# Attention and recurrence mixed, then product-key expert routing with gathered weights

A Trainium2 kernel in Tile, and a series of changes to it. Each change is traced through the code, then its result is given.

The kernel projects 256 tokens into attention and recurrent branches, mixes them with the residual in PSUM, normalises, and then routes each token to product-key experts. The PE multiplies operands that the ACT, vector and GpSimd engines split into high and low parts, and eight PSUM banks under the tag `ps` hold the accumulations. Generators such as `route()`, `scores` and `send` are interleaved with the weight stream by `tick`, which fixes the order in which their instructions are written. Routing scores, staged gates and gathered expert rows share five `row` slots, while the gates of one token half at a time sit in `Gs` and are sent to `Gd` by DMA. The framework derives semaphores and slot releases from that written order, and the set `done` holds back steps that need an earlier one.

## The inputs

The reference program's inputs, by name, type and shape:

~~~text
x: float32 [1, 256, 2048]
positions: int32 [1, 256]
w_in: float32 [1, 2048, 5120]
conv_w: float32 [1, 4, 1024]
conv_b: float32 [1, 1024]
rg_w_a: float32 [1, 8, 128, 128]
rg_b_a: float32 [1, 1024]
rg_w_x: float32 [1, 8, 128, 128]
rg_b_x: float32 [1, 1024]
lru_lambda: float32 [1, 1024]
gn_attn: float32 [1, 1024]
gn_rec: float32 [1, 1024]
w_out: float32 [1, 2048, 2048]
ln1_g: float32 [1, 2048]
ln1_b: float32 [1, 2048]
peer_wq: float32 [1, 2048, 2048]
peer_keys1: float32 [1, 128, 128]
peer_keys2: float32 [1, 128, 128]
peer_u: float32 [1, 16384, 2048]
peer_v: float32 [1, 16384, 2048]
ln2_g: float32 [1, 2048]
ln2_b: float32 [1, 2048]
~~~

## The kernel

This version passes the check below. Parts that the changes do not touch are left out, as marked.

~~~python
import math
from contextlib import ExitStack
import numpy as np
import concourse.bass as bass
import concourse.tile as tile
from concourse import mybir
from concourse._compat import with_exitstack
F32 = mybir.dt.float32
F32R = mybir.dt.float32r
F16 = mybir.dt.float16
I32 = mybir.dt.int32
U32 = mybir.dt.uint32
AF = mybir.ActivationFunctionType
ALU = mybir.AluOpType
AX = mybir.AxisListType
PSUM = bass.MemoryType.PSUM
P = 128
D = 2048
ND = D // P
T = 256
NT = T // P
H = 8
HD = 128
KTOP = 16
NK = 128
ALPHA = 2.0 ** 0.25
EPS = 1e-5
EPS_SCALED = EPS / math.sqrt(2.0)
MASK = -1e30
LOWEST = -3.0e38
CAND = [(a, b) for a in range(KTOP) for b in range(KTOP) if (a + 1) * (b + 1) <= KTOP]
NCAND = len(CAND)
CSEG = []
for _a in range(5):
    CSEG.append((sum((KTOP // (i + 1)) for i in range(_a)), _a, 1, KTOP // (_a + 1)))
CSEG.append((CSEG[-1][0] + CSEG[-1][3], 5, 3, 2))
CSEG.append((CSEG[-1][0] + 6, 8, 8, 1))
V_CONVW, V_CONVB, V_BA, V_BX, V_LAM, V_GNA, V_GNR, V_G1, V_B1 = 0, 32, 40, 48, 56, 64, 72, 80, 96
NVEC = 112
TWO_PI = 2.0 * math.pi
TURN_SCALE = float(np.nextafter(np.float32(TWO_PI), np.float32(0)))
PIECE_LOG = (20, 9, -2)
RND = 1.5 * 2.0 ** 23
GATE_SCALE = 2.0 ** 15
D0 = 48
LISTS = {"A": (0, D0, 28, 9, 38), "B": (D0, NK, 45, 16, 62)}
WQ_EVERY, WQ_TICK = 4, 2.0
U_EVERY, U_TICK, C_TICK, MIX_SPAN, M_EVERY, F_EVERY = 1000, 4.5, 2.6, 1.0, 1, 2
L_EVERY, L_TICK, M_TICK = 1000, 0.5, 2.0
STAGED = 80
CHOICE = [(0, None), (1, None), (2, 0), (3, 0), (2, 1), (3, 1)]
PRE, HOTS, ROWS = 0, 4, 5
RAWS, HIS, LOS = 4, 4, 3
SEND_RATE, SEND_RATE_1 = 1.2, 0.25
def _turn_parts(scale):
    f = (scale / TWO_PI) % 1.0
    if f > 0.5:
        f -= 1.0
    hi = round(f * 2.0 ** 12) / 2.0 ** 12
    mid = round((f - hi) * 2.0 ** 24) / 2.0 ** 24
    lo = f - hi - mid
    return hi, mid, lo
@with_exitstack
def hybrid_layer_kernel(ctx: ExitStack, tc: tile.TileContext, t):
    nc = tc.nc
    dve, act, pool, pe = nc.vector, nc.scalar, nc.gpsimd, nc.tensor
    const = ctx.enter_context(tc.tile_pool(name="const", bufs=1))
    big = ctx.enter_context(tc.tile_pool(name="big", bufs=1))
    stream = ctx.enter_context(tc.tile_pool(name="stream", bufs=3))
    psum = ctx.enter_context(tc.tile_pool(name="psum", bufs=8, space=PSUM))
    dram = ctx.enter_context(tc.tile_pool(name="dram", bufs=1, space=bass.MemoryType.DRAM))
    def bank(name):
        return psum.tile([P, 512], F32, tag="ps", name=name)
    sides = []
    def side(gen, rate=None):
        sides.append([gen, 0.0, rate])
    def tick(n=1.0):
        for s in list(sides):
            s[1] += n if s[2] is None else s[2]
            while s[1] > 0:
                c = next(s[0], None)
                if c is None:
                    sides.remove(s)
                    break
                s[1] -= c
    def flush():
        while sides:
            tick()
    def load(src):
        raw = stream.tile([P, 1024], F32, tag="raw", name="raw", bufs=RAWS)
        nc.sync.dma_start(raw, src)
        return raw
    def weights(src, eng=None):
        return split(load(src), eng)
    def split(raw, eng=None):
        hi = stream.tile([P, 1024], F32R, tag="hi", name="hi", bufs=HIS)
        lo = stream.tile([P, 1024], F32R, tag="lo", name="lo", bufs=LOS)
        act.copy(hi, raw)
        (eng or dve).tensor_sub(lo, raw, hi.bitcast(F32))
        return hi, lo
    def mm3(out, ah, al, bh, bl, start, stop):
        pe.matmul(out, ah, bh, start=start, stop=False)
        pe.matmul(out, al, bh, start=False, stop=False)
        pe.matmul(out, ah, bl, start=False, stop=stop)
    xhl = big.tile([P, ND, 2, T], F32R, tag="act", name="xhl")
    def load_x(u):
        raw = load(t["xT"][u])
        hi = xhl[:, 4 * u:4 * u + 4, 0, :]
        r3 = raw.rearrange("p (d t) -> p d t", d=4)
        act.copy(hi, r3)
        dve.tensor_sub(xhl[:, 4 * u:4 * u + 4, 1, :], r3, hi.bitcast(F32))
    front = ExitStack()
    misc = front.enter_context(tc.tile_pool(name="misc", bufs=1))
    small = front.enter_context(tc.tile_pool(name="small", bufs=2))
    fr = front.enter_context(tc.tile_pool(name="front", bufs=1))
    def f8(shape, name, dt=F32):
        return fr.tile(shape, dt, tag="f8", name=name, bufs=11)
    ident = const.tile([P, P], F32, name="ident")
    identr = const.tile([P, P], F32R, name="identr")
    vec = const.tile([P, NVEC], F32, name="vec")
    keysT = const.tile([P, 2, NK], F32, name="keysT")
    iota = const.tile([P, NK], F32, name="iota")
    pidx = const.tile([P, 1], F32, name="pidx")
    mult_c = misc.tile([P, 384], F32, name="mult_c")
    bias_c = misc.tile([P, 384], F32, name="bias_c")
    pos_i = misc.tile([P, NT], I32, name="pos_i")
    freq = misc.tile([P, 64], F32, name="freq")
    rope = misc.tile([P, 2, NT, 2, 2, 64], F32, name="rope")
    def setup():
# ... lines 130 to 142 left out
        pos_f = misc.tile([P, NT], F32, name="pos_f")
        dve.tensor_copy(pos_f, pos_i)
        RW = [P, NT, 64]
        ang, acc, piece, tr, rd, fine = (misc.tile(RW, F32, name=n) for n in
# ... lines 147 to 149 left out
        def wrap(x):
            dve.tensor_scalar(rd, x, RND, RND, op0=ALU.add, op1=ALU.subtract)
            dve.tensor_sub(x, x, rd)
        for j, lg in enumerate(PIECE_LOG):
# ... lines 154 to 157 left out
            dve.tensor_sub(ang, ang, piece)
            dst = acc if j == 0 else tr
            dve.tensor_scalar(dst, piece, hi * inv, None, op0=ALU.mult)
            wrap(dst)
            if j:
                dve.tensor_add(acc, acc, tr)
                dve.scalar_tensor_tensor(fine, piece, mid * inv, fine, op0=ALU.mult, op1=ALU.add)
            else:
                dve.tensor_scalar(fine, piece, mid * inv, None, op0=ALU.mult)
            dve.scalar_tensor_tensor(fine, piece, lo * inv, fine, op0=ALU.mult, op1=ALU.add)
# ... lines 168 to 179 left out
    def rsqrt(dst, src, scale, eps, post, pl, tag):
        w = list(src.shape)
        y = pl.tile(w, F32, tag=tag + "y", name="rs_y", bufs=1)
        q = pl.tile(w, F32, tag=tag + "q", name="rs_q", bufs=1)
        dve.tensor_scalar(y, src, scale, eps, op0=ALU.mult, op1=ALU.add)
        act.activation(q, y, AF.Sqrt, bias=0.0, scale=1.0)
        dve.reciprocal(dst, q)
        dve.tensor_tensor(q, dst, dst, op=ALU.mult)
        dve.tensor_tensor(q, q, y, op=ALU.mult)
        dve.tensor_scalar(q, q, -0.5 * post, 1.5 * post, op0=ALU.mult, op1=ALU.add)
        dve.tensor_tensor(dst, dst, q, op=ALU.mult)
# ... lines 191 to 193 left out
    def project(c, name):
        ps = [bank(f"{name}{i}") for i in range(NT)]
        for g in range(8):
            if c == 0 and g % 2 == 0:
                load_x(g // 2)
            wh, wl = weights(t["w_qkv"][c, g])
# ... lines 200 to 207 left out
    def rotate(ps, which, half):
# ... lines 209 to 211 left out
        for i in range(NT):
            src = ps[i].rearrange("p (h d) -> p h d", h=4)
            A = small.tile([P, 4, HD], F32, tag="ropeA", name="ropeA")
            B = small.tile([P, 4, HD], F32, tag="ropeB", name="ropeB", bufs=1)
# ... lines 216 to 224 left out
        for i in range(NT):
            tp = bank("rtp")
            for h in range(4):
                pe.transpose(tp[:, h * P:(h + 1) * P], rot[i][:, h, :], ident)
            act.copy(dst[:, :, i * P:(i + 1) * P], tp.rearrange("p (h d) -> p h d", h=4))
            yield 1
    PART = ((0, 128), (128, 384))
    def attend(half, ps):
        v = f8([P, NT, 512], f"v{half}")
        vn[half] = v
        for i in range(NT):
            act.copy(v[:, i, :], ps[i])
        yield 2
        qT, kT = qkT[0, half], qkT[1, half]
        for pair in range(2):
            hs = (2 * pair, 2 * pair + 1)
            scs = {}
            for h in hs:
                scs[h] = sc = bank("sc")
                pe.matmul(sc[:, 0:128], qT[:, h, 0:128], kT[:, h, 0:128], start=True, stop=True)
                pe.matmul(sc[:, 128:384], qT[:, h, 128:256], kT[:, h, :], start=True, stop=True)
            yield 1
            pr, dens = {}, {}
            for h in hs:
                sc = scs[h]
                s = small.tile([P, 384], F32, tag="s", name="s")
                mx = small.tile([P, NT], F32, tag="mx", name="mx")
                p = small.tile([P, 384], F32, tag="p", name="p")
                den = small.tile([P, NT], F32, tag="den", name="den")
                for i, (lo, hi) in enumerate(PART):
                    dve.tensor_tensor_reduce(out=s[:, lo:hi], in0=sc[:, lo:hi], in1=bias_c[:, lo:hi], scale=1.0,
                                             scalar=LOWEST, op0=ALU.add, op1=ALU.max, accum_out=mx[:, i:i + 1])
                nmx = small.tile([P, NT], F32, tag="nmx", name="nmx")
# ... lines 258 to 270 left out
            for h in hs:
# ... lines 272 to 274 left out
                pT[h] = small.tile([P, 384], F32, tag="pT", name="pT")
                act.copy(pT[h], tp[:, 0:384])
            yield 1
            for h in hs:
# ... lines 279 to 289 left out
    def attn_mix():
        ssq = misc.tile([P, NT], F32, name="ssq")
        ra = misc.tile([P, NT], F32, name="ra")
# ... lines 293 to 303 left out
        for i in range(NT):
            for q in range(2):
# ... lines 306 to 308 left out
                raw = small.tile([P, 4, P], F32, tag="ropeA", name="mraw")
                gn = vec[:, V_GNA + 4 * q:V_GNA + 4 * q + 4].unsqueeze(2).to_broadcast([P, 4, P])
                dve.tensor_tensor(raw, tp.rearrange("p (h t) -> p h t", h=4), gn, op=ALU.mult)
                hi = mixA[0][:, 4 * q:4 * q + 4, i * P:(i + 1) * P]
                act.copy(hi, raw)
                dve.tensor_sub(mixA[1][:, 4 * q:4 * q + 4, i * P:(i + 1) * P], raw, hi.bitcast(F32))
                yield 1
    sp2 = const.tile([P, 8], F32, name="sp2")
    sp4 = const.tile([P, 8], F32, name="sp4")
    hb = const.tile([P, 16], F32, name="hb")
    ones = const.tile([P, P], F32, name="ones")
    def decay():
        lam = vec[:, V_LAM:V_LAM + 8]
        e1, e2, e3 = (misc.tile([P, 8], F32, name=n) for n in ("e1", "e2", "e3"))
# ... lines 323 to 346 left out
    def pair(ps, wh, wl, sl, m, dt):
        if dt:
            pe.matmul(ps[:, 0:T], wl[:, sl], m[:, dt, 0, :], start=False, stop=False)
        pe.matmul(ps, wh[:, sl], m[:, dt].rearrange("p a t -> p (a t)"), start=dt == 0, stop=dt == ND - 1)
        if not dt:
            pe.matmul(ps[:, 0:T], wl[:, sl], m[:, dt, 0, :], start=False, stop=False)
    def fold(dst, ps, pl):
        tmp = pl.tile([P, T], F32, tag="fold", name="fold")
        act.copy(tmp, ps[:, T:2 * T])
        dve.tensor_tensor(dst, ps[:, 0:T], tmp, op=ALU.add)
    wg = f8([P, 2, 8, P], "wg")
    rg = {}
    def inputs_of(n, ps):
        xr = small.tile([P, T], F32, tag="xr", name="xr")
# ... lines 361 to 380 left out
        nt = small.tile([P, T], F32, tag="xr", name="nt")
# ... lines 382 to 395 left out
    def gate_of(n, ps):
        ge, rec, sqp = rg["ge"], rg["rec"], rg["sqp"]
        fold(ge[:, n, :], ps, small)
        act.activation(ge[:, n, :], ge[:, n, :], AF.Gelu_apprx_tanh, bias=0.0, scale=1.0)
        yield 1
        dve.tensor_tensor(rec[:, n, :], rec[:, n, :], ge[:, n, :], op=ALU.mult)
        act.activation(sqp[:, n, :], rec[:, n, :], AF.Square, bias=0.0, scale=1.0)
        yield 1
        if n == 7:
            yield from rec_mix()
    mixR = []
    def rec_mix():
# ... lines 408 to 411 left out
        rr = misc.tile([P, T], F32, name="rr")
        rsqrt(rr, ssp[:, 0:T], 1.0 / (H * HD), EPS, 1.0 / ALPHA, small, "rr")
        yield 1
        for n in range(8):
            dve.scalar_tensor_tensor(rec[:, n, :], rec[:, n, :], vec[:, V_GNR + n:V_GNR + n + 1], rr,
                                     op0=ALU.mult, op1=ALU.mult)
            act.copy(mixR[0][:, n, :], rec[:, n, :])
            dve.tensor_sub(mixR[1][:, n, :], rec[:, n, :], mixR[0][:, n, :].bitcast(F32))
            if n % 2:
                yield 1
    side(setup())
    def recur(ns):
        for n in ns:
            ps = bank("rec")
            for q in range(2):
                wh, wl = weights(t["w_rec"][n, q])
                for j in range(8):
                    pair(ps, wh, wl, slice(j * P, (j + 1) * P), xhl, 8 * q + j)
                tick()
            side(inputs_of(n, ps) if n < 8 else gate_of(n - 8, ps))
    for half in range(2):
        for which in range(2):
            ps = project(3 * half + which, "qk"[which])
            side(rotate(ps, which, half))
            if half == 0 and which == 1:
                nc.sync.dma_start(wg, t["w_gate"])
                side(decay())
        ps = project(3 * half + 2, "v")
        if half:
            def both(ps=ps):
                yield from attend(1, ps)
                yield from attn_mix()
            side(both())
        else:
            side(attend(0, ps))
            for k in ("xc", "tA", "tI", "dd", "rec"):
# ... lines 448 to 454 left out
    st = misc.tile([P, NT, 4, 6], F32, name="st")
    zp = {}
    def project_out(nch, part):
        if part == 0:
            zp[nch] = [bank(f"z{i}") for i in range(NT)]
        mix = mixA if part == 0 else mixR
        for g in range(4):
            wh, wl = weights(t["w_out"][nch, 4 * part + g])
            for i in range(NT):
                for j in range(2):
                    k = 2 * g + j
                    mm3(zp[nch][i], mix[0][:, k, i * P:(i + 1) * P], mix[1][:, k, i * P:(i + 1) * P],
                        wh[:, j * 512:(j + 1) * 512], wl[:, j * 512:(j + 1) * 512],
                        start=part == 0 and k == 0, stop=part == 1 and k == 7)
            tick()
        if part == 0:
            for i in range(NT):
                for j in range(4):
                    for hl in range(2):
                        pe.matmul(zp[nch][i][:, j * P:(j + 1) * P], xhl[:, 4 * nch + j, hl, i * P:(i + 1) * P],
                                  identr, start=False, stop=False)
    def evac_out(nch):
        for i in range(NT):
            dve.bn_stats(st[:, i, nch, :], zp[nch][i])
            act.copy(z[i][:, nch * 512:(nch + 1) * 512], zp[nch][i])
    project_out(0, 0)
    project_out(1, 0)
    flush()
    for nch in range(4):
        if nch >= 2:
            project_out(nch, 0)
        project_out(nch, 1)
        evac_out(nch)
    hT = big.tile([P, ND, 2, T], F32R, tag="act", name="hT")
    cf = []
    for i in range(NT):
        mv = small.tile([P, 2], F32, tag=f"mv{i}", name="mv")
        dve.bn_aggr(mv, st[:, i].rearrange("p a b -> p (a b)"))
        rs = small.tile([P, 1], F32, tag=f"rs{i}", name="rs")
        rsqrt(rs, mv[:, 1:2], 1.0, EPS_SCALED, 1.0, small, f"ln{i}")
        cf.append((mv[:, 0:1], rs))
    for q in range(4):
        for i in range(NT):
# ... lines 498 to 502 left out
            raw = small.tile([P, 4, P], F32, tag="ropeA", name="hraw")
            for j in range(4):
                dt = 4 * q + j
                act.activation(raw[:, j, :], tp[:, j * P:(j + 1) * P], AF.Identity,
                               bias=vec[:, V_B1 + dt:V_B1 + dt + 1], scale=vec[:, V_G1 + dt:V_G1 + dt + 1])
            hi = hT[:, 4 * q:4 * q + 4, 0, i * P:(i + 1) * P]
            dve.tensor_copy(hi, raw)
            dve.tensor_sub(hT[:, 4 * q:4 * q + 4, 1, i * P:(i + 1) * P], raw, hi.bitcast(F32))
    front.close()
    rt = ctx.enter_context(tc.tile_pool(name="route", bufs=1))
    gather = ctx.enter_context(tc.tile_pool(name="gather", bufs=ROWS))
    low = ExitStack()
    gpool = low.enter_context(tc.tile_pool(name="gpool", bufs=1))
    Gs = gpool.tile([P, NK, P], F32, name="Gs")
    Gd = dram.tile([NK, P, T], F32, name="Gd")
    sco = [gather.tile([P, 8, T], F32, tag="row", name=f"sco{x}") for x in range(2)]
    ex = gather.tile([P, 8, T], F32, tag="row", name="ex")
    ex = ex.rearrange("p a b -> p (a b)")[:, 0:6 * P].rearrange("p (i c h k) -> p i c h k", i=NT, c=3, h=H)
    slot = rt.tile([P, 2, T], F16, name="slot")
    gate = rt.tile([P, 2, T], F16, name="gate")
    irep = rt.tile([P, NK, 4], F16, name="irep")
    iotab = rt.tile([P, NK], F16, name="iotab")
    upper = rt.tile([P, NK], F32, name="upper")
    pick = rt.tile([P, 4, P], F16, name="pick")
    quarter = rt.tile([P, 1], F32, name="quarter")
    def tables():
        pool.iota(irep, pattern=[[1, NK], [0, 4]], base=0, channel_multiplier=0,
                  allow_small_or_imprecise_dtypes=True)
        pool.tensor_copy(iotab, iota)
        pool.affine_select(upper, ones, pattern=[[1, NK]], compare_op=ALU.is_gt, fill=0.0, base=0,
# ... lines 533 to 535 left out
        m32 = rt.tile([P, 4, 32], F32, tag="qf", name="m32")
        pool.iota(m32, pattern=[[0, 4], [1, 32]], base=0, channel_multiplier=0,
                  allow_small_or_imprecise_dtypes=True)
        for b in range(4):
            dve.tensor_scalar(pick[:, b, :], m32.rearrange("p a b -> p (a b)"), 32.0 * b, pidx, op0=ALU.add,
                              op1=ALU.is_equal)
        yield 1.5
    def top16(vals, idx, s):
        dve.max(vals[:, 0:8], s)
        dve.max_index(idx[:, 0:8], vals[:, 0:8], s)
        dve.match_replace(s, vals[:, 0:8], s, LOWEST)
        dve.max(vals[:, 8:16], s)
        dve.max_index(idx[:, 8:16], vals[:, 8:16], s)
    def scores(gq, ps):
        r0 = 4 * (gq % 2)
        for j in range(4):
            qf = rt.tile([P, T], F32, tag="qf", name="qf")
            fold(qf, ps[j], rt)
            yield 0.4
            if j % 2 == 0:
                sc = bank("ks")
            for i in range(NT):
                c0 = (2 * (j % 2) + i) * NK
                pe.matmul(sc[:, c0:c0 + NK], qf[:, i * P:(i + 1) * P], keysT[:, j % 2, :], start=True, stop=True)
            if j % 2:
                act.copy(sco[gq // 2][:, r0 + j - 1:r0 + j + 1, :], sc.rearrange("p (j k) -> p j k", j=2))
        ready.add(gq)
    def choose(gq, half=None):
        r0 = 4 * (gq % 2)
        tiles = range(NT) if half is None else [half]
        G4 = len(tiles) * 2
        vals = rt.tile([P, G4, 2, KTOP], F32, tag="vals", name="vals")
        idx = rt.tile([P, G4, 2, KTOP], U32, tag="idx", name="idx")
        for n, i in enumerate(tiles):
            for j in range(4):
                g4, f = 2 * n + j // 2, j % 2
                top16(vals[:, g4, f], idx[:, g4, f], sco[gq // 2][:, r0 + j, i * P:(i + 1) * P])
                yield 0.65
        idf = rt.tile([P, G4, 2, KTOP], F32, tag="idf", name="idf")
        dve.tensor_copy(idf, idx)
        dve.tensor_scalar(idf[:, :, 0, :], idf[:, :, 0, :], float(NK), None, op0=ALU.mult)
        cs = rt.tile([P, G4, NCAND], F32, tag="cs", name="cs")
        ce = rt.tile([P, G4, NCAND], F32, tag="ce", name="ce")
        for dst, src in ((cs, vals), (ce, idf)):
            for off, a0, na, nb in CSEG:
                dve.tensor_tensor(dst[:, :, off:off + na * nb].rearrange("p h (a b) -> p h a b", a=na),
                                  src[:, :, 0, a0:a0 + na].unsqueeze(3).to_broadcast([P, G4, na, nb]),
                                  src[:, :, 1, 0:nb].unsqueeze(2).to_broadcast([P, G4, na, nb]), op=ALU.add)
            yield 0.8
        top = rt.tile([P, G4, KTOP], F32, tag="top", name="top")
        pos = rt.tile([P, G4, KTOP], U32, tag="idx", name="pos")
        for g4 in range(G4):
            top16(top[:, g4], pos[:, g4], cs[:, g4])
            yield 0.55
        pf = rt.tile([P, G4, KTOP], F32, tag="vals", name="pf")
        dve.tensor_copy(pf, pos)
        gt = rt.tile([P, G4, KTOP], F32, tag="gt", name="gt")
        dve.tensor_tensor(gt, top, top[:, :, 0:1].to_broadcast([P, G4, KTOP]), op=ALU.subtract)
        act.activation(gt, gt, AF.Exp, bias=0.0, scale=1.0)
        eid = rt.tile([P, G4, KTOP], F32, tag="idf", name="eid")
        for g4 in range(G4):
            for s8 in range(0, KTOP, 4):
                shp = [P, 4, NCAND]
                eq = rt.tile(shp, F32, tag="eq", name="eq", bufs=2)
                dve.tensor_tensor(eq, iota[:, 0:NCAND].unsqueeze(1).to_broadcast(shp),
                                  pf[:, g4, s8:s8 + 4].unsqueeze(2).to_broadcast(shp), op=ALU.is_equal)
                dve.tensor_tensor(eq, eq, ce[:, g4, :].unsqueeze(1).to_broadcast(shp), op=ALU.mult)
                yield 0.55
                dve.tensor_reduce(eid[:, g4, s8:s8 + 4], eq, axis=AX.X, op=ALU.add)
                yield 0.28
        den = rt.tile([P, G4], F32, tag="gden", name="gden")
        dve.tensor_reduce(den, gt, axis=AX.X, op=ALU.add)
        dve.tensor_scalar(den, den, ALPHA / GATE_SCALE, None, op0=ALU.mult)
        dve.reciprocal(den, den)
        for n, i in enumerate(tiles):
            hs = slice(2 * gq, 2 * gq + 2)
            g2 = slice(2 * n, 2 * n + 2)
            dve.tensor_tensor(ex[:, i, 2, hs], gt[:, g2], den[:, g2].unsqueeze(2).to_broadcast([P, 2, KTOP]),
                              op=ALU.mult)
            dve.tensor_scalar(ex[:, i, 0, hs], eid[:, g2], 1.0 / NK, -63.5 / NK, op0=ALU.mult, op1=ALU.add)
            dve.tensor_scalar(ex[:, i, 0, hs], ex[:, i, 0, hs], RND, RND, op0=ALU.add, op1=ALU.subtract)
            dve.scalar_tensor_tensor(ex[:, i, 1, hs], ex[:, i, 0, hs], -float(NK), eid[:, g2],
                                     op0=ALU.mult, op1=ALU.add)
        yield 0.7 * len(tiles)
    def slots(i):
        tp = bank("stp")
        for c in range(3):
            pe.transpose(tp[:, c * P:(c + 1) * P], ex[:, i, c].rearrange("p h k -> p (h k)"), ident)
        sl = slice(i * P, (i + 1) * P)
        act.copy(slot[:, :, sl], tp[:, 0:256].rearrange("p (a t) -> p a t", a=2))
        rest = rt.tile([P, P], F32, tag="qf", name="rest")
        act.copy(gate[:, 0, sl], tp[:, 256:384])
        dve.tensor_sub(rest, tp[:, 256:384], gate[:, 0, sl])
        act.copy(gate[:, 1, sl], rest)
        yield 0.8
    G_SHAPE = [P, NK, 4]
    done = set()
    def across(x):
        return x.unsqueeze(1).to_broadcast(G_SHAPE)
    def spread(half, staged):
        wait = []
        stage = []
        def finish():
# ... lines 639 to 645 left out
            if t0 < staged:
                if t0 % 16 == 0:
                    stage.append(gather.tile([P, NK, 16], F32, tag="row", name="stage"))
                dst = stage[-1][:, :, t0 % 16:t0 % 16 + 4]
            else:
                dst = Gs[:, :, t0:t0 + 4]
            act.activation(dst.rearrange("p i t -> p t i"), gp.rearrange("p (t i) -> p t i", t=4), AF.Copy, bias=0.0,
                           scale=1.0 / GATE_SCALE)
        for t0 in range(0, P, 4):
            sl = slice(half * P + t0, half * P + t0 + 4)
            oa = rt.tile(G_SHAPE, F16, tag="ta", name="oa", bufs=HOTS)
            ob = rt.tile(G_SHAPE, F16, tag="tb", name="ob", bufs=HOTS)
            if t0 == staged:
                while staged and ("sent", 0) not in done:
                    yield 2.6
            dve.tensor_tensor(oa, irep, across(slot[:, 0, sl]), op=ALU.is_equal)
# ... lines 662 to 666 left out
            for x in range(2):
                pt = rt.tile(G_SHAPE, F16, tag=f"tp{x}", name=f"part{x}", bufs=HOTS)
# ... lines 669 to 675 left out
        for n, x in enumerate(stage):
            act.copy(Gs[:, :, 16 * n:16 * n + 16], x)
    def send(half):
        for c in range(0, NK, 8):
            tc.keep_in_program_order(act.dma_start(
                Gd[c:c + 8, :, half * P:(half + 1) * P].rearrange("i p t -> p i t"), Gs[:, c:c + 8, :]))
            yield 1.0
        done.add(("sent", half))
    lists = {}
    for which, (lo, hi, t0_end, t1_start, tiles) in LISTS.items():
        lists[which] = dict(lo=lo, hi=hi, t0_end=t0_end, t1_start=t1_start, tiles=tiles,
                            idx=const.tile([P, tiles], I32, name=f"lidx{which}"),
                            valid=const.tile([P, tiles], F32, name=f"valid{which}"))
    idx4 = const.tile([P, 4, lists["B"]["tiles"]], I32, name="idx4")
    bad = const.tile([P, 8], F32, name="bad")
    flag = const.tile([P, 1], I32, name="flag")
    def listing(which):
        L = lists[which]
        lo, hi, TL = L["lo"], L["hi"], L["tiles"]
        C = hi - lo
        cls = rt.tile([P, 3, C], F32, tag="cls", name="cls")
        run = rt.tile([P, 3, C], F32, tag="run", name="run")
        pp = rt.tile([P, 2, C], F32, tag="pp", name="pp")
# ... lines 699 to 705 left out
        tot = rt.tile([P, 4], F32, tag="tot", name="tot")
# ... lines 707 to 712 left out
        base = rt.tile([P, 8], F32, tag="base", name="base")
        act.copy(base, bp[:, 0:8])
        na, nb, n_c = base[:, 4:5], base[:, 5:6], base[:, 6:7]
        dve.tensor_tensor(nb, na, nb, op=ALU.add)
# ... lines 717 to 730 left out
        atb = rt.tile([P, C], F16, tag="atb", name="atb")
        pkb = rt.tile([P, C], F16, tag="pkb", name="pkb")
# ... lines 733 to 739 left out
        def finish():
            c0, om, ok = wait.pop(0)
            for j in range(4):
                pe.matmul(lp[:, 0:2 * TL], om[:, :, j], ok[:, :, :, j].rearrange("p a k -> p (a k)"),
                          start=c0 + j == 0, stop=c0 + j == C - 1)
        for c0 in range(0, C, 4):
            sl = slice(c0, c0 + 4)
            shp = [P, TL, 4]
            om = rt.tile(G_SHAPE, F16, tag="ta", name="om", bufs=HOTS)
            eq = rt.tile(shp, F16, tag="tb", name="eqk", bufs=HOTS)
            ok = rt.tile([P, 2, TL, 4], F16, tag="tp0", name="ok", bufs=HOTS)
# ... lines 751 to 760 left out
        lf = rt.tile([P, 2, TL], F32, tag="cls", name="lf")
        act.copy(lf, lp[:, 0:2 * TL].rearrange("p (a k) -> p a k", a=2))
        if which == "B":
            lfb = rt.tile([P, 2, TL], F16, tag="atb", name="lfb")
# ... lines 765 to 769 left out
            q4 = rt.tile([P, 4, 2, TL], F32, tag="run", name="q4")
            act.copy(q4.rearrange("p b a k -> p (b a k)"), ip[:, 0:8 * TL])
            dve.scalar_tensor_tensor(q4[:, :, 0], q4[:, :, 0], float(NK), q4[:, :, 1], op0=ALU.mult, op1=ALU.add)
            dve.tensor_scalar(idx4, q4[:, :, 0], 4.0, quarter, op0=ALU.mult, op1=ALU.add)
        dve.scalar_tensor_tensor(lf[:, 0], lf[:, 0], float(NK), lf[:, 1], op0=ALU.mult, op1=ALU.add)
        dve.tensor_copy(L["idx"], lf[:, 0])
        yield 1.5
        done.add(which)
    def route():
        yield from tables()
        for gq, half in CHOICE:
            while gq not in ready:
                yield 2.6
            yield from choose(gq, half)
            if half is not None and (gq, half) == max(x for x in CHOICE if x[1] == half):
                yield from slots(half)
                if half == 0:
                    cnt["ps"] = bank("count")
                    done.add("chosen")
                    yield from spread(0, 0)
                    side(send(0), SEND_RATE)
        yield from spread(1, STAGED)
        yield from listing("B")
        side(send(1), SEND_RATE_1)
        yield from listing("A")
        for c in range(1, 6):
# ... lines 796 to 802 left out
    def relief(every):
        nonlocal unit
        unit += 1
        return None if unit % every == 0 else pool
    side(route())
    for gq in range(4):
        ps = [bank(f"q{j}") for j in range(4)]
        for g in range(8):
            wh, wl = weights(t["wq"][gq, g], relief(WQ_EVERY))
            for d in range(2):
                for j in range(4):
                    pair(ps[j], wh, wl, slice(d * 512 + j * P, d * 512 + (j + 1) * P), hT, 2 * g + d)
            tick(WQ_TICK)
        side(scores(gq, ps))
    Ad = {"A": dram.tile([D0, P, T], F32, name="AdA"),
          "B": dram.tile([lists["B"]["tiles"], P, T], F32, name="AdB")}
    halves = [[i for i in range(NT) if (k < lists["B"]["t0_end"], k >= lists["B"]["t1_start"])[i]]
              for k in range(lists["B"]["tiles"])]
    def project_u(ps, wh, wl, q, hv):
        for j in range(8):
            sl = slice(j * P, (j + 1) * P)
            dt = 8 * q + j
            if len(hv) == 2:
                pe.matmul(ps[:, 0:T], wh[:, sl], hT[:, dt, 0, :], start=dt == 0, stop=False)
                pe.matmul(ps[:, 0:T], wh[:, sl], hT[:, dt, 1, :], start=False, stop=False)
                pe.matmul(ps[:, 0:T], wl[:, sl], hT[:, dt, 0, :], start=False, stop=dt == ND - 1)
            else:
                ts = slice(hv[0] * P, (hv[0] + 1) * P)
                if dt:
# ... lines 832 to 835 left out
    def activate(ps, dst, hv):
        av = rt.tile([P, T], F32, tag="av", name="av", bufs=3)
        if len(hv) == 2:
            act.activation(av, ps[:, 0:T], AF.Gelu_apprx_tanh, bias=0.0, scale=1.0)
            act.dma_start(dst, av)
        else:
            tmp = rt.tile([P, P], F32, tag="half", name="half", bufs=2)
            act.copy(tmp, ps[:, P:T])
            dve.tensor_tensor(tmp, ps[:, 0:P], tmp, op=ALU.add)
            act.activation(av[:, 0:P], tmp, AF.Gelu_apprx_tanh, bias=0.0, scale=1.0)
            act.dma_start(dst[:, hv[0] * P:(hv[0] + 1) * P], av[:, 0:P])
    def dense(k, every):
        ps = bank("u")
        for q in range(2):
            wh, wl = weights(t["u"][k, q], relief(every))
            project_u(ps, wh, wl, q, (0, 1))
            if "B" in done and len(todo) > 4 * len(order) - 4 * AHEAD:
                fetch(1)
            tick(M_TICK if "A" in done else U_TICK if "chosen" in done else C_TICK)
        activate(ps, Ad["A"][k], (0, 1))
    fetched = {}
    todo = []
    def fetch(n=1):
        while n and todo:
            k, b = todo.pop(0)
            if b == 0:
                fetched[k] = gather.tile([P, D], F32, tag="row", name="ug")
            pool.indirect_dma_start(out=fetched[k][:, b * 512:(b + 1) * 512], out_offset=None, in_=t["un"],
                                    in_offset=bass.IndirectOffsetOnAxis(ap=idx4[:, b, k:k + 1], axis=0))
            n -= 1
    def listed(k, n):
        ps = bank("u")
        src = fetched.pop(k).rearrange("p (b x j) -> p x b j", b=4, x=ND)
        for q in range(2):
            raw = stream.tile([P, 1024], F32, tag="raw", name="raw", bufs=RAWS)
            dve.transpose(raw.rearrange("p (x b j) -> p x b j", x=8, b=4), src[:, 8 * q:8 * q + 8])
            wh, wl = split(raw, pool if (2 * n + q) % L_EVERY == L_EVERY - 1 else None)
            project_u(ps, wh, wl, q, halves[k])
            fetch(2)
            tick(L_TICK)
        activate(ps, Ad["B"][k], halves[k])
    def spaced(a, b):
        return [x for _, _, x in sorted([((i + 0.5) / len(a), 0, x) for i, x in enumerate(a)] +
                                        [((i + 0.5) / len(b), 1, x) for i, x in enumerate(b)], key=lambda y: y[:2])]
    def by_class(t0_end, t1_start, tiles, a=1.0, b=1.0):
        keyed = [((k + 0.5) / t1_start * a, k) for k in range(t1_start)]
        keyed += [((k + 0.5) / (t0_end - t1_start) * b, t1_start + k) for k in range(t0_end - t1_start)]
        return keyed + [((k + 0.5) / (tiles - t0_end), t0_end + k) for k in range(tiles - t0_end)]
# ... lines 884 to 888 left out
    AHEAD = ROWS - 1
    k = 0
    while k < PRE or k < D0 and len(todo) > 4 * len(order) - 4 * AHEAD:
        dense(k, (F_EVERY if "B" in done else U_EVERY) if "chosen" in done else 1000)
        k += 1
    while "B" not in done:
        tick(U_TICK)
    fetch(max(0, 4 * AHEAD - (4 * len(order) - len(todo))))
    for n, j in enumerate(spaced(order, [("dense", x) for x in range(k, D0)])):
        if isinstance(j, tuple):
            dense(j[1], M_EVERY)
        else:
            listed(j, n)
    flush()
    low.close()
    vp = ctx.enter_context(tc.tile_pool(name="vp", bufs=1))
    identw = vp.tile([P, 4, P], F32R, name="identw")
# ... lines 906 to 908 left out
    for i in range(NT):
        for j in range(4):
            for m in range(4):
                for hl in range(2):
                    first = m == 0 and hl == 0
                    pe.matmul(yb[i][j] if first else yb[i][j][:, m * P:(m + 1) * P],
                              hT[:, 4 * j + m, hl, i * P:(i + 1) * P],
                              identw.rearrange("p a b -> p (a b)") if first else identr, start=first, stop=False)
    fin = vp.tile([P, 4, D], F32, tag="fin", name="fin", bufs=1)
    for r in range(2):
# ... lines 919 to 923 left out
    def users(which, k):
        L = lists[which]
        return [i for i in range(NT) if (k < L["t0_end"], k >= L["t1_start"])[i]]
# ... lines 927 to 929 left out
    st2 = rt.tile([P, NT, 4, 6], F32, name="st2")
    def settle(i):
        for j in range(4):
            dve.bn_stats(st2[:, i, j, :], yb[i][j])
            act.copy(fin[:, i, j * 512:(j + 1) * 512], yb[i][j])
    def finish(i, stats, y):
        mv = rt.tile([P, 2], F32, tag="mv2", name="mv2", bufs=2)
        dve.bn_aggr(mv, stats[:, i].rearrange("p a b -> p (a b)"))
        rs = rt.tile([P, 1], F32, tag="rs2", name="rs2", bufs=2)
# ... lines 939 to 947 left out
    for n, (which, k) in enumerate(order):
        L = lists[which]
        use = users(which, k)
        cols = slice(use[0] * P, (use[-1] + 1) * P)
        vr = gather.tile([P, D], F32, tag="row", name="vr")
        off = bass.IndirectOffsetOnAxis(ap=L["idx"][:, k:k + 1], axis=0)
        pool.indirect_dma_start(out=vr, out_offset=None, in_=t["v"], in_offset=off)
        gr = vp.tile([P, T], F32, tag="gr", name="gr", bufs=3)
        pool.indirect_dma_start(out=gr, out_offset=None, in_=Grows, in_offset=off)
        ar = vp.tile([P, T], F32, tag="ar", name="ar", bufs=3)
        if which == "A":
            pool.indirect_dma_start(out=ar, out_offset=None, in_=Arows, in_offset=off)
        else:
            nc.sync.dma_start(ar[:, cols], Ad["B"][k][:, cols])
        wr = vp.tile([P, T], F32, tag="wr", name="wr", bufs=2)
        dve.scalar_tensor_tensor(wr[:, cols], gr[:, cols], L["valid"][:, k:k + 1], ar[:, cols], op0=ALU.mult,
                                 op1=ALU.mult)
        wh = vp.tile([P, T], F32R, tag="vwh", name="vwh", bufs=2)
        wl = vp.tile([P, T], F32R, tag="vwl", name="vwl", bufs=2)
        act.copy(wh[:, cols], wr[:, cols])
        dve.tensor_sub(wl[:, cols], wr[:, cols], wh[:, cols].bitcast(F32))
        for c in range(2):
# ... lines 970 to 980 left out
    with tc.If(need > 0):
        for i in range(NT):
            for j in range(4):
                hb4 = bank("dh")
                for m in range(4):
                    for hl in range(2):
                        first = m == 0 and hl == 0
                        pe.matmul(hb4 if first else hb4[:, m * P:(m + 1) * P],
                                  hT[:, 4 * j + m, hl, i * P:(i + 1) * P],
                                  identw.rearrange("p a b -> p (a b)") if first else identr, start=first,
# ... lines 991 to 993 left out
        with tc.For_i(0, NK, 1) as it:
# ... lines 995 to 998 left out
            wr = vp.tile([P, T], F32, tag="wr", name="dwr", bufs=2)
            act.activation(wr, ps[:, 0:T], AF.Gelu_apprx_tanh, bias=0.0, scale=1.0)
            gr = vp.tile([P, T], F32, tag="gr", name="dgr", bufs=3)
            nc.sync.dma_start(gr, Gd[bass.ds(it, 1)].rearrange("a p d -> (a p) d"))
            dve.tensor_tensor(wr, wr, gr, op=ALU.mult)
            vr = gather.tile([P, D], F32, tag="row", name="dvr")
# ... lines 1005 to 1028 left out
    def cols512(a):
        n = a.shape[1] // 512
        return a.reshape(8, 2, P, n, 512).transpose(3, 0, 2, 1, 4).reshape(n, 8, P, 1024)
# ... lines 1032 to 1038 left out
    def cv(a):
        return a.reshape(-1, P).T
# ... lines 1041 to 1050 left out
def kernel(**inputs):
# ... lines 1052 to 1055 left out
    aps = {k: nc.dram_tensor(k, a.shape, mybir.dt.from_np(a.dtype), kind="ExternalInput").ap()
           for k, a in arrays.items()}
    aps["out"] = nc.dram_tensor("out", (T, D), F32, kind="ExternalOutput").ap()
# ... lines 1059 to 1064 left out
~~~

## The check

Each version is built for the chip and then run in the instruction-level simulator with its race detector on. The run must end, and the outputs must be finite and agree with the reference within bounds. A version can fail by a data race (a PSUM bank conflict among them), a semaphore race, a deadlock, NaN or inf, wrong values, a read of memory that it has not written, or a refusal by the build. The simulator fills memory that was never written with NaN and refuses most reads of bytes that still belong to an earlier tile. Tile gives a tile its slot at its first write; tiles of one tag take their slots in the order in which the code first writes them, while other ready work may be reordered; a deadlock over slots is found when the kernel is built.

## Change 1, to the kernel above

~~~diff
--- before.py
+++ after.py
@@ -45,7 +45,7 @@
 D0 = 48
 LISTS = {"A": (0, D0, 28, 9, 38), "B": (D0, NK, 45, 16, 62)}
 WQ_EVERY, WQ_TICK = 4, 2.0
-U_EVERY, U_TICK, C_TICK, MIX_SPAN, M_EVERY, F_EVERY = 1000, 4.5, 2.6, 1.0, 1, 2
+U_EVERY, U_TICK, C_TICK, MIX_SPAN, M_EVERY, F_EVERY = 1000, 3.6, 2.6, 1.0, 1, 2
 L_EVERY, L_TICK, M_TICK = 1000, 0.5, 2.0
 STAGED = 80
 CHOICE = [(0, None), (1, None), (2, 0), (3, 0), (2, 1), (3, 1)]
~~~

The change lowers `U_TICK` from 4.5 to 3.6, so each `tick(U_TICK)` advances the unrated side generators, `route()` among them, by less work per step. Two things are to be checked: whether every first write under the tags `row` and `ps` finds a slot whose earlier holder can be released, and whether `listing("B")` is emitted before any `fetch` reads `idx4`.

`U_TICK` acts only in `dense` once `"chosen"` is in `done`, and in `while "B" not in done: tick(U_TICK)`. `"chosen"` follows `choose(3, 0)`, before which `route()` waits until `ready` holds 3, so all four `scores` have evacuated their banks by then. From there `dense` holds one `u` bank across its two ticks, and `activate` reads it last without needing `route()`. Wherever 3.6 cuts the generator, its own banks meet one `u` bank, or none in the waiting loop, which is the set that 4.5 gives.

Under `row`, `choose(3, 1)` and `slots(1)` emit the last reads of `sco` and `ex` before `spread(1, STAGED)` writes a `stage` tile. The 80 / 16 = 5 `stage` tiles fit five slots, and their copies into `Gs` precede every `ug`.

`listing("B")` writes `idx4` ahead of `done.add(which)`. `dense` calls `fetch(1)` only behind `"B" in done`, and the remaining `fetch` calls stand after the waiting loop. Smaller ticks therefore add steps, and no read of `idx4` moves ahead of its write.

Verdict: it passes the check.

Result: the version passed the check.

## Change 2, to the kernel above

~~~diff
--- before.py
+++ after.py
@@ -51,7 +51,7 @@
 CHOICE = [(0, None), (1, None), (2, 0), (3, 0), (2, 1), (3, 1)]
 PRE, HOTS, ROWS = 0, 4, 5
 RAWS, HIS, LOS = 4, 4, 3
-SEND_RATE, SEND_RATE_1 = 1.2, 0.25
+SEND_RATE, SEND_RATE_1 = 0.8, 0.25
 def _turn_parts(scale):
     f = (scale / TWO_PI) % 1.0
     if f > 0.5:
~~~

The change lowers `SEND_RATE` from 1.2 to 0.8, so `send(0)` issues its sixteen DMAs from `Gs` to `Gd` over more ticks. Two things are to be checked: whether `spread(1, STAGED)` writes `Gs` only after every `send(0)` DMA that reads it is emitted, and whether the wait on `("sent", 0)` ends while the `row` and `ps` slots held during it can still be released.

`spread(1, STAGED)` sends every step with `t0 < 80` to a `stage` tile. At `t0 == staged` it yields until `("sent", 0)` is in `done`, and `send(0)` adds that entry only after its sixteenth `act.dma_start`. Direct writes to columns 80 to 127 and the closing `act.copy(Gs[:, :, 16 * n:16 * n + 16], x)` come later in the code, so all sixteen reads of `Gs` are emitted first. The Trainium skill's page "DMA: Bandwidth & Descriptors" says a full completion increment means the data has landed; the framework generates that wait.

During the wait up to five `stage` tiles hold `row` slots. The next `row` writer, `fetch`, needs `"B"` in `done`, which follows `spread(1, STAGED)`, so none is pending. `dense` goes on with one `u` bank at a time, freed by `activate`, however many steps pass.

Sixteen yields of 1.0 cost 16 / 0.8 = 20 ticks of credit. Each yield of 2.6 returns to `tick`, which credits `send(0)`, and `while "B" not in done: tick(U_TICK)` keeps calling it after the last `dense`. The wait ends.

Verdict: it passes the check.

Result: the version passed the check.

## Change 3, on top of change 2

~~~diff
--- before.py
+++ after.py
@@ -45,9 +45,9 @@
 D0 = 48
 LISTS = {"A": (0, D0, 28, 9, 38), "B": (D0, NK, 45, 16, 62)}
 WQ_EVERY, WQ_TICK = 4, 2.0
-U_EVERY, U_TICK, C_TICK, MIX_SPAN, M_EVERY, F_EVERY = 1000, 4.5, 2.6, 1.0, 1, 2
+U_EVERY, U_TICK, C_TICK, MIX_SPAN, M_EVERY, F_EVERY = 1000, 3.6, 2.6, 1.0, 1, 2
 L_EVERY, L_TICK, M_TICK = 1000, 0.5, 2.0
-STAGED = 80
+STAGED = 64
 CHOICE = [(0, None), (1, None), (2, 0), (3, 0), (2, 1), (3, 1)]
 PRE, HOTS, ROWS = 0, 4, 5
 RAWS, HIS, LOS = 4, 4, 3
@@ -515,9 +515,9 @@
     gpool = low.enter_context(tc.tile_pool(name="gpool", bufs=1))
     Gs = gpool.tile([P, NK, P], F32, name="Gs")
     Gd = dram.tile([NK, P, T], F32, name="Gd")
-    sco = [gather.tile([P, 8, T], F32, tag="row", name=f"sco{x}") for x in range(2)]
-    ex = gather.tile([P, 8, T], F32, tag="row", name="ex")
-    ex = ex.rearrange("p a b -> p (a b)")[:, 0:6 * P].rearrange("p (i c h k) -> p i c h k", i=NT, c=3, h=H)
+    scratch = Gs.rearrange("p a b -> p (a b)")
+    sco = scratch[:, 0:16 * T].rearrange("p (r t) -> p r t", r=16)
+    ex = scratch[:, 16 * T:16 * T + 6 * P].rearrange("p (i c h k) -> p i c h k", i=NT, c=3, h=H)
     slot = rt.tile([P, 2, T], F16, name="slot")
     gate = rt.tile([P, 2, T], F16, name="gate")
     irep = rt.tile([P, NK, 4], F16, name="irep")
@@ -547,7 +547,7 @@
         dve.max(vals[:, 8:16], s)
         dve.max_index(idx[:, 8:16], vals[:, 8:16], s)
     def scores(gq, ps):
-        r0 = 4 * (gq % 2)
+        r0 = 4 * gq
         for j in range(4):
             qf = rt.tile([P, T], F32, tag="qf", name="qf")
             fold(qf, ps[j], rt)
@@ -558,10 +558,10 @@
                 c0 = (2 * (j % 2) + i) * NK
                 pe.matmul(sc[:, c0:c0 + NK], qf[:, i * P:(i + 1) * P], keysT[:, j % 2, :], start=True, stop=True)
             if j % 2:
-                act.copy(sco[gq // 2][:, r0 + j - 1:r0 + j + 1, :], sc.rearrange("p (j k) -> p j k", j=2))
+                act.copy(sco[:, r0 + j - 1:r0 + j + 1, :], sc.rearrange("p (j k) -> p j k", j=2))
         ready.add(gq)
     def choose(gq, half=None):
-        r0 = 4 * (gq % 2)
+        r0 = 4 * gq
         tiles = range(NT) if half is None else [half]
         G4 = len(tiles) * 2
         vals = rt.tile([P, G4, 2, KTOP], F32, tag="vals", name="vals")
@@ -569,7 +569,7 @@
         for n, i in enumerate(tiles):
             for j in range(4):
                 g4, f = 2 * n + j // 2, j % 2
-                top16(vals[:, g4, f], idx[:, g4, f], sco[gq // 2][:, r0 + j, i * P:(i + 1) * P])
+                top16(vals[:, g4, f], idx[:, g4, f], sco[:, r0 + j, i * P:(i + 1) * P])
                 yield 0.65
         idf = rt.tile([P, G4, 2, KTOP], F32, tag="idf", name="idf")
         dve.tensor_copy(idf, idx)
~~~

The change places `sco` and `ex` inside `Gs` instead of `row` tiles, indexes score rows by `4 * gq`, and sets `STAGED` to 64 and `U_TICK` to 3.6. Two things are to be checked: whether every `sco` and `ex` value is read for the last time before `spread` writes its bytes of `Gs`, and whether the `stage` tiles and direct writes together fill every `Gs` column of half 1.

`CHOICE` puts `(2, 1)` and `(3, 1)` after `spread(0, 0)`, whose 32 steps overwrite all of `Gs`. Row `r`, half `i` of `sco` is `Gs[:, 2 * r + i, :]`, so `choose(2, 1)` takes slices 17, 19, 21 and 23 after they became gates. The half-1 part of `ex` from `gq` 0 and 1 is lost the same way. These values are not read for the last time before the overwrite.

With `STAGED = 64`, four tiles of 16 columns are copied and columns 64 to 127 are written directly: 128 in all, so half 1 is filled.

`top16` also writes: `dve.match_replace(s, vals[:, 0:8], s, LOWEST)` puts -3.0e38 into those slices. The four calls cost 2.6 of the 3.6 that `route()` gets per tick, and `send(0)`, later in `sides`, reaches `c = 16` only on its third tick. That DMA carries -3.0e38 into `Gd`. In `wr`, the product with an activation above 1.134 passes the fp32 maximum and is infinite. The wrong choice of experts stays finite, so only the final comparison could see it.

Verdict: it produces NaN or inf.

Result: the version produced NaN or inf.

~~~text
NonfiniteError: wr_14369 has 67 nonfinite elements, 0.2044677734375%
~~~

## Change 4, to the kernel above

~~~diff
--- before.py
+++ after.py
@@ -467,7 +467,7 @@
                         wh[:, j * 512:(j + 1) * 512], wl[:, j * 512:(j + 1) * 512],
                         start=part == 0 and k == 0, stop=part == 1 and k == 7)
             tick()
-        if part == 0:
+        if part == 0 and nch == 3:
             for i in range(NT):
                 for j in range(4):
                     for hl in range(2):
@@ -475,8 +475,13 @@
                                   identr, start=False, stop=False)
     def evac_out(nch):
         for i in range(NT):
-            dve.bn_stats(st[:, i, nch, :], zp[nch][i])
-            act.copy(z[i][:, nch * 512:(nch + 1) * 512], zp[nch][i])
+            zc = z[i][:, nch * 512:(nch + 1) * 512]
+            if nch < 3:
+                dve.tensor_tensor(zc, zp[nch][i], zc, op=ALU.add)
+                dve.bn_stats(st[:, i, nch, :], zc)
+            else:
+                dve.bn_stats(st[:, i, nch, :], zp[nch][i])
+                act.copy(zc, zp[nch][i])
     project_out(0, 0)
     project_out(1, 0)
     flush()
~~~

The change keeps the identity matmuls that add `xhl` only for `nch == 3`, and for the other chunks makes `evac_out` add `zp` to what `z` already holds. Two things are to be checked: whether `z[i]` holds the residual input in columns of chunks 0 to 2 before `evac_out` reads them, and whether the residual enters each of the four chunks exactly once before `bn_stats`.

`evac_out(0)` with `i = 0` now begins with `dve.tensor_tensor(zc, zp[nch][i], zc, op=ALU.add)`, so `z[0][:, 0:512]` is an input. In the version it starts from, `evac_out` used `z` only as the output of `act.copy(z[i][:, nch * 512:(nch + 1) * 512], zp[nch][i])`. That copy supplied all 512 columns and kept nothing from before, while the residual came from `xhl` through `identr`. The diff adds no load or copy into `z`, and the matmuls of `project_out` write only the `zp` banks. The loop over `nch` reaches chunk 0 first, so the addition reads columns that have received no value.

For the residual, `part == 0 and nch == 3` admits two matmuls, `hl` 0 and 1, per 128 columns, so chunk 3 receives it once. Chunks 0, 1 and 2 receive it from neither the PE nor `z`.

That second fault would show only in the values. The unwritten read is met earlier, at the first `tensor_tensor`, before `bn_stats` of chunk 0.

Verdict: it reads memory that it has not written, or goes out of bounds.

Result: the version read memory that it had not written, or went out of bounds.

~~~text
RuntimeError: Attempt to read data for sbuf tensor z0_2443 (id: 399) accessed memory that's potentially conflicting with
  - sq_2098 (line 117, id: 349)
~~~

## Change 5, on top of change 1

~~~diff
--- before.py
+++ after.py
@@ -47,7 +47,7 @@
 WQ_EVERY, WQ_TICK = 4, 2.0
 U_EVERY, U_TICK, C_TICK, MIX_SPAN, M_EVERY, F_EVERY = 1000, 3.6, 2.6, 1.0, 1, 2
 L_EVERY, L_TICK, M_TICK = 1000, 0.5, 2.0
-STAGED = 80
+STAGED = 64
 CHOICE = [(0, None), (1, None), (2, 0), (3, 0), (2, 1), (3, 1)]
 PRE, HOTS, ROWS = 0, 4, 5
 RAWS, HIS, LOS = 4, 4, 3
~~~

The change lowers `STAGED` from 80 to 64, so `spread(1, STAGED)` fills four `stage` tiles instead of five and turns to direct `Gs` writes sooner. Two things are to be checked: whether direct writes from column 64 on follow every `send(0)` DMA that reads `Gs`, and whether the `row` slots taken by `sco`, `ex`, `stage` and `ug` are released in the order their first writes need.

`t0` steps by 4, so it meets `t0 == staged` exactly at 64. There `spread(1, STAGED)` yields until `("sent", 0)` is in `done`, an entry that `send(0)` makes only after its sixteenth DMA. Columns 0 to 63 go to `stage` tiles. The direct writes of columns 64 to 127 and the closing copies stand behind the wait, so every write of half 1 to `Gs` follows all sixteen reads in the code. Four tiles of 16 columns plus 64 direct ones make 128.

For the `row` slots, `sco[0]` is last read in `choose(1, None)`, `sco[1]` in `choose(3, 1)`, and `ex` by the transposes of `slots(1)`. All three stand before the first `stage` write, so four `stage` tiles find room in five slots.

The `stage` tiles are last read by the copies that end `spread`, which depend only on instructions already emitted. A `ug` row is first written by `fetch` after `listing("B")`, hence after those copies. At most `AHEAD` = 4 rows are fetched ahead, with a fifth begun while `listed` reads the oldest. No release waits on a later first write.

Verdict: it passes the check.

Result: the version passed the check.

## Change 6, on top of change 1

~~~diff
--- before.py
+++ after.py
@@ -51,7 +51,7 @@
 CHOICE = [(0, None), (1, None), (2, 0), (3, 0), (2, 1), (3, 1)]
 PRE, HOTS, ROWS = 0, 4, 5
 RAWS, HIS, LOS = 4, 4, 3
-SEND_RATE, SEND_RATE_1 = 1.2, 0.25
+SEND_RATE, SEND_RATE_1 = 0.8, 0.25
 def _turn_parts(scale):
     f = (scale / TWO_PI) % 1.0
     if f > 0.5:
@@ -515,9 +515,9 @@
     gpool = low.enter_context(tc.tile_pool(name="gpool", bufs=1))
     Gs = gpool.tile([P, NK, P], F32, name="Gs")
     Gd = dram.tile([NK, P, T], F32, name="Gd")
-    sco = [gather.tile([P, 8, T], F32, tag="row", name=f"sco{x}") for x in range(2)]
-    ex = gather.tile([P, 8, T], F32, tag="row", name="ex")
-    ex = ex.rearrange("p a b -> p (a b)")[:, 0:6 * P].rearrange("p (i c h k) -> p i c h k", i=NT, c=3, h=H)
+    scratch = Gs.rearrange("p a b -> p (a b)")
+    sco = scratch[:, 0:16 * T].rearrange("p (r t) -> p r t", r=16)
+    ex = scratch[:, 16 * T:16 * T + 6 * P].rearrange("p (i c h k) -> p i c h k", i=NT, c=3, h=H)
     slot = rt.tile([P, 2, T], F16, name="slot")
     gate = rt.tile([P, 2, T], F16, name="gate")
     irep = rt.tile([P, NK, 4], F16, name="irep")
@@ -547,7 +547,7 @@
         dve.max(vals[:, 8:16], s)
         dve.max_index(idx[:, 8:16], vals[:, 8:16], s)
     def scores(gq, ps):
-        r0 = 4 * (gq % 2)
+        r0 = 4 * gq
         for j in range(4):
             qf = rt.tile([P, T], F32, tag="qf", name="qf")
             fold(qf, ps[j], rt)
@@ -558,10 +558,10 @@
                 c0 = (2 * (j % 2) + i) * NK
                 pe.matmul(sc[:, c0:c0 + NK], qf[:, i * P:(i + 1) * P], keysT[:, j % 2, :], start=True, stop=True)
             if j % 2:
-                act.copy(sco[gq // 2][:, r0 + j - 1:r0 + j + 1, :], sc.rearrange("p (j k) -> p j k", j=2))
+                act.copy(sco[:, r0 + j - 1:r0 + j + 1, :], sc.rearrange("p (j k) -> p j k", j=2))
         ready.add(gq)
     def choose(gq, half=None):
-        r0 = 4 * (gq % 2)
+        r0 = 4 * gq
         tiles = range(NT) if half is None else [half]
         G4 = len(tiles) * 2
         vals = rt.tile([P, G4, 2, KTOP], F32, tag="vals", name="vals")
@@ -569,7 +569,7 @@
         for n, i in enumerate(tiles):
             for j in range(4):
                 g4, f = 2 * n + j // 2, j % 2
-                top16(vals[:, g4, f], idx[:, g4, f], sco[gq // 2][:, r0 + j, i * P:(i + 1) * P])
+                top16(vals[:, g4, f], idx[:, g4, f], sco[:, r0 + j, i * P:(i + 1) * P])
                 yield 0.65
         idf = rt.tile([P, G4, 2, KTOP], F32, tag="idf", name="idf")
         dve.tensor_copy(idf, idx)
~~~

The change places `sco` and `ex` inside `Gs` instead of `row` tiles, indexes score rows by `4 * gq`, and lowers `SEND_RATE` to 0.8. Two things are to be checked: whether the `sco` rows that `choose(2, 1)` and `choose(3, 1)` read still hold scores after `spread(0, 0)`, and whether `Gs` holds only gate values of half 0 in all that `send(0)` reads.

`spread(0, 0)` runs with `staged` equal to 0, so each of its 32 steps writes `Gs[:, :, t0:t0 + 4]` directly and all 128 slices become gates. `choose(2, 1)` and `choose(3, 1)` come after it in `route()`. Row `r`, half 1 of `sco` is `Gs[:, 2 * r + 1, :]`, so for `gq = 2` and `r0 = 8` they are slices 17, 19, 21 and 23, which hold gates where scores stood. That makes half 1 choose wrongly, with finite numbers.

`send(0)` reads eight slices per DMA, and `c = 16` covers 16 to 23. It joins `sides` behind `route()`. With 0.8 per tick its third DMA falls on its third tick, while the four `top16` calls of `choose(2, 1)` need 2.6 of the 3.6 that `route()` receives in one. Each call runs `dve.match_replace(s, vals[:, 0:8], s, LOWEST)` in place, so eight values per partition of each slice are -3.0e38 when the DMA reads them.

`gr` gathers those gates, and `wr` multiplies them by `valid` and `ar`. The product with an activation above 1.134 exceeds the fp32 maximum of 3.4e38, so `wr` becomes infinite before any output is compared.

Verdict: it produces NaN or inf.

Result: the version produced NaN or inf.

~~~text
NonfiniteError: wr_14371 has 67 nonfinite elements, 0.2044677734375%
~~~

## Change 7, on top of change 2

~~~diff
--- before.py
+++ after.py
@@ -45,7 +45,7 @@
 D0 = 48
 LISTS = {"A": (0, D0, 28, 9, 38), "B": (D0, NK, 45, 16, 62)}
 WQ_EVERY, WQ_TICK = 4, 2.0
-U_EVERY, U_TICK, C_TICK, MIX_SPAN, M_EVERY, F_EVERY = 1000, 4.5, 2.6, 1.0, 1, 2
+U_EVERY, U_TICK, C_TICK, MIX_SPAN, M_EVERY, F_EVERY = 1000, 3.6, 2.6, 1.0, 1, 2
 L_EVERY, L_TICK, M_TICK = 1000, 0.5, 2.0
 STAGED = 80
 CHOICE = [(0, None), (1, None), (2, 0), (3, 0), (2, 1), (3, 1)]
@@ -515,9 +515,9 @@
     gpool = low.enter_context(tc.tile_pool(name="gpool", bufs=1))
     Gs = gpool.tile([P, NK, P], F32, name="Gs")
     Gd = dram.tile([NK, P, T], F32, name="Gd")
-    sco = [gather.tile([P, 8, T], F32, tag="row", name=f"sco{x}") for x in range(2)]
-    ex = gather.tile([P, 8, T], F32, tag="row", name="ex")
-    ex = ex.rearrange("p a b -> p (a b)")[:, 0:6 * P].rearrange("p (i c h k) -> p i c h k", i=NT, c=3, h=H)
+    scratch = Gs.rearrange("p a b -> p (a b)")
+    sco = scratch[:, 0:16 * T].rearrange("p (r t) -> p r t", r=16)
+    ex = scratch[:, 16 * T:16 * T + 6 * P].rearrange("p (i c h k) -> p i c h k", i=NT, c=3, h=H)
     slot = rt.tile([P, 2, T], F16, name="slot")
     gate = rt.tile([P, 2, T], F16, name="gate")
     irep = rt.tile([P, NK, 4], F16, name="irep")
@@ -558,10 +558,10 @@
                 c0 = (2 * (j % 2) + i) * NK
                 pe.matmul(sc[:, c0:c0 + NK], qf[:, i * P:(i + 1) * P], keysT[:, j % 2, :], start=True, stop=True)
             if j % 2:
-                act.copy(sco[gq // 2][:, r0 + j - 1:r0 + j + 1, :], sc.rearrange("p (j k) -> p j k", j=2))
+                act.copy(sco[:, r0 + j - 1:r0 + j + 1, :], sc.rearrange("p (j k) -> p j k", j=2))
         ready.add(gq)
     def choose(gq, half=None):
-        r0 = 4 * (gq % 2)
+        r0 = 4 * gq
         tiles = range(NT) if half is None else [half]
         G4 = len(tiles) * 2
         vals = rt.tile([P, G4, 2, KTOP], F32, tag="vals", name="vals")
@@ -569,7 +569,7 @@
         for n, i in enumerate(tiles):
             for j in range(4):
                 g4, f = 2 * n + j // 2, j % 2
-                top16(vals[:, g4, f], idx[:, g4, f], sco[gq // 2][:, r0 + j, i * P:(i + 1) * P])
+                top16(vals[:, g4, f], idx[:, g4, f], sco[:, r0 + j, i * P:(i + 1) * P])
                 yield 0.65
         idf = rt.tile([P, G4, 2, KTOP], F32, tag="idf", name="idf")
         dve.tensor_copy(idf, idx)
~~~

The change places `sco` and `ex` inside `Gs` instead of `row` tiles, sets `r0` to `4 * gq` in `choose`, and lowers `U_TICK` to 3.6. Two things are to be checked: whether the `sco` rows that `scores` writes for each `gq` are those that `choose` reads, and whether every `sco` and `ex` value is read for the last time before `spread` writes its bytes of `Gs`.

`scores` keeps `r0 = 4 * (gq % 2)`, while `choose` now uses `r0 = 4 * gq`, both on the 16-row `sco` view of `Gs`. For `gq` 0 and 1 they agree on rows 0 to 3 and 4 to 7. For `gq = 2`, `scores` writes rows 0 to 3 again, and for `gq = 3` rows 4 to 7. Rows 8 to 15, which are elements 2048 to 4095 of `scratch`, get no scores, and `ex` begins at 16 * T = 4096, beyond them.

As to the overwrite, `spread(0, 0)` fills all of `Gs` before `choose(2, 1)` and `choose(3, 1)` read `sco`, so half 1 would choose from gates. That is a second fault, but `CHOICE` puts `(2, 0)` ahead of `slots(0)` and `spread(0, 0)`.

In `choose(2, 0)` the first `dve.max(vals[:, 0:8], s)` reads row 8, columns 0 to 127. Nothing has written those bytes as `Gs`: `gpool` opens after `front.close()`, and they are left from earlier tiles. The read of unwritten memory happens there.

Verdict: it reads memory that it has not written, or goes out of bounds.

Result: the version read memory that it had not written, or went out of bounds.

~~~text
RuntimeError: Attempt to read data for sbuf tensor Gs_3300 (id: 519) accessed memory that's potentially conflicting with
  - mixRl_2442 (line 117, id: 398)
~~~
